# A change to a kernel

A Trainium2 kernel in raw Bass. Each change is traced through the code before it is run; then its result is given, and at the end why.

## The inputs

From the reference program:

~~~python
D_MODEL = 1024
BATCH = 1
SEQ = 256
DEPTH = 2
GRID_W = 64
CTX_LEN = 256
HEAD_DIM = 64
ATTN_HEADS = 8
KV_HEADS = 2
Q_PER_KV = ATTN_HEADS // KV_HEADS
ATTN_WIDTH = ATTN_HEADS * HEAD_DIM
KV_WIDTH = KV_HEADS * HEAD_DIM
WINDOW = 128
BLOCK = 128
FOURIER_GROUPS = 4
FOURIER_GROUP_DIM = 64
FOURIER_WIDTH = FOURIER_GROUPS * FOURIER_GROUP_DIM
CONV_GROUPS = 4
CONV_WIDTH = 256
CONV_TAPS = 3
MIX_WIDTH = ATTN_WIDTH + FOURIER_WIDTH + CONV_WIDTH
PROJ_SIZES = (ATTN_WIDTH, KV_WIDTH, KV_WIDTH, ATTN_WIDTH,
              FOURIER_WIDTH, FOURIER_WIDTH,
              CONV_WIDTH, CONV_WIDTH, CONV_WIDTH, CONV_WIDTH)
PROJ_WIDTH = 2 * ATTN_WIDTH + 2 * KV_WIDTH + 2 * FOURIER_WIDTH + 4 * CONV_WIDTH
ROPE_FREQS = HEAD_DIM // 4
ROPE_BASE = 10000.0
NORM_EPS = 1e-6
N_EVEN = (DEPTH + 1) // 2
N_ODD = DEPTH // 2
N_MOD = 9
D_FF = 2816
EPS = 1e-6
DA_HEADS = 4
DA_HD = 64
DA_VD = 2 * DA_HD
ML_HEADS = 4
ML_QK = 64
ML_V = 128
ML_CONV = 3
GLA_HEADS = 4
GLA_K = 128
CHUNK = 64
def setup_inputs(seed=0):
    out = dict(first_inputs(seed))
    for name, value in second_inputs(seed + 1).items():
        if name != "x":
            out[name + "_2"] = value
    return out
def setup_inputs(seed=0):
    import zlib
    import numpy as np
    out = dict(_drawn_inputs(seed))
    spreads = {}
    factors = {'b_mod': 3.092,
     'sink': 21.561,
     'conv_b': 8.0,
     'mlstm_conv_b_2': 3.831,
     'mlstm_norm_g_2': 3.322}
    for name, (base, spread) in spreads.items():
        noise = np.random.default_rng([zlib.crc32(name.encode()), seed]).standard_normal(out[name].shape)
        drawn = base * np.exp(spread * noise) if base else spread * noise
        out[name] = jnp.asarray(drawn.astype(out[name].dtype))
    for name, factor in factors.items():
        out[name] = (out[name] * factor).astype(out[name].dtype)
    return out
~~~

## The kernel

This version passes the check below. Parts that the changes do not touch are left out, as marked.

~~~python
import math
from contextlib import ExitStack
import numpy as np
import concourse.bass as bass
from concourse import mybir
F32 = mybir.dt.float32
U32 = mybir.dt.uint32
F32R = mybir.dt.float32r
ALU = mybir.AluOpType
ACT = mybir.ActivationFunctionType
AX = mybir.AxisListType
P = 128
D = 1024
KC = D // P
SEQ = 256
CTX = 256
NT = SEQ + CTX
TT = NT // P
# ... lines 19 to 31 left out
GLA_HEADS = 4
CHUNK = 64
LAM_INIT = 0.8 - 0.6 * math.exp(-0.3 * 0)
GLA_TAU = 16.0
STAGE = 2
RING = 4
DEEP = 4
LEAD = 3
# ... lines 40 to 96 left out
        self.kind, self.rises, self.kw, self.start = kind, rises, kw, {}
    def at(self, name, k=0):
        return self.start.get(name, 0) + k
# ... lines 100 to 114 left out
def plan():
    ph = []
    def add(kind, rises, **kw):
        ph.append(Phase(kind, rises, **kw))
# ... lines 119 to 125 left out
    def gemm(w, col0, n, evac, tok=(0, NT), src="h", ks=(KC,), row0=0, fed=True, peel=False, sumsq=None, hper=0, order=tuple(range(KC)), rises=None, **kw):
        per = 2 if evac == "tok" else len(ks)
        r = gemm_rises(n, per, evac, fed, sumsq, (tok[1] - tok[0]) // SEQ)
        for name, count in (rises or {}).items():
            r[name] = r.get(name, 0) + count
        host = None
        if hper:
            host, hosted = take(hper * (n // 4))
            r.update(hosted)
        add("gemm", r, hper=hper, host=host, order=order, w=w, col0=col0, n=n, evac=evac, tok=tok, src=src, ks=ks,
            per=per, step=2 if evac == "tok" else 4, row0=row0, fed=fed, peel=peel or not fed or sumsq == "resid", sumsq=sumsq, **kw)
# ... lines 137 to 159 left out
    for l in range(DEPTH):
        both = l < DEPTH - 1
        nt = NT if both else SEQ
        if l == 0:
# ... lines 164 to 168 left out
            gemm(("w_in", l), 0, 4, "copy", dst=0, hper=2)
            gemm(("w_in", l), 512, 4, "copy", dst=4, hper=2)
            gemm(("w_in", l), 1024, 6, "copy", dst=8, hper=4)
            add("gates", {"gates_done": 1}, nt=nt)
            gemm(("w_in", l), 1792, 8, "copy", dst=14, fed=False, hper=4)
            modvec(0, 0, (1,))
            modvec(0, 1, (0,))
        else:
            gemm(("w_in", l), 0, 4, "copy", tok=(0, nt), dst=0, extra="post_c",
                 rises={"rstd_ready": 1, "added": 4, "presq": 3, "pre_added": 2})
            gemm(("w_in", l), 768, 4, "copy", tok=(0, nt), dst=6, extra="sum_c", rises={"presq": 1, "ms_sum": 1, "rms_ready": 1, "diag_ready": 1})
            gemm(("w_in", l), 1280, 4, "copy", tok=(0, nt), dst=10, extra="pre_c", norm=(1, 0), first=0, done=(0, 0, 0),
                 rises={"rstd_ready": 1, "t_ready": 8, "hi_ready": 6, "h_ready": 4})
            add("gates", {"gates_done": 1}, nt=nt)
            gemm(("w_in", l), 1792, 4, "copy", tok=(0, nt), dst=14, extra="pre_c", norm=(1, 0), first=4, done=(8, 6, 4),
                 rises={"hi_ready": 2, "h_ready": 4})
            gemm(("w_in", l), 512, 2, "copy", dst=4)
            gemm(("w_in", l), 2304, 4, "copy", tok=(0, nt), dst=18, fed=False)
# ... lines 187 to 194 left out
        if both:
            gemm(("w_out", l), 0, 4, "post", tok=(0, nt), dst=0, l=l, sumsq="y", hper=4, order=OUT_ORDER, clear=True, adds=4,
                 rises={"sq_used": 4, "sums_clear": 1})
            host, hosted = take(4)
            add("cross", {**hosted, "unit_done": 4, "w_hi": 4, "w_ready": 4, "x_done": 4, **{f"bank_free{b}": 2 for b in range(4)}, "sq_ready": 8, "sq_used": 6,
                          "ms_sum": 3, "rms_ready": 3, "diag_ready": 3, "rstd_ready": 2, "added": 4, "presq": 4, "pre_added": 2, **HALF_H}, l=l, host=host)
        else:
            gemm(("w_out", l), 0, 4, "post", tok=(0, nt), dst=0, l=l, sumsq="y", hper=2, order=OUT_ORDER, clear=True, adds=4, extra="sum_ctx2", norm=(2, 0), first=-3, done=(0, 0, 0),
                 rises={"sq_used": 4, "sums_clear": 1, "ms_sum": 1, "rms_ready": 1, "diag_ready": 1, "rstd_ready": 1, "presq": 4, "pre_added": 2, "t_ready": 2})
            gemm(("w_out", l), 512, 4, "post", tok=(0, nt), dst=4, l=l, sumsq="y", order=OUT_ORDER, clear=False, adds=3, extra="pre_ctx2", norm=(2, 0),
                 first=1, done=(2, 0, 0), rises={"sq_used": 3, "t_ready": 6, "hi_ready": 8, "h_ready": 8})
            add("mask", {})
    for l in range(DEPTH):
        last = l == DEPTH - 1
        if l:
            modvec(1, l, (0, 1, 2))
        def ffn(i, nt, hpers):
            w = ("ffn_w_in_2", l, i)
            if (l, i) == (0, 0):
                add("head", {"unit_done": 4, "w_hi": 4, "w_ready": 4, "c_done": 2, **{f"bank_free{b}": 1 for b in range(4)}, "ms_sum": 2, "rms_ready": 2,
# ... lines 215 to 218 left out
            for half in range(2):
                if (l, i, half) == (0, 0, 0):
                    gemm(w, 2 * P, 2 * FH - 4, "swiglu", tok=(0, nt), dst=2, hper=hpers[0])
                    modvec(1, 0, (0,), (1,))
                else:
                    gemm(w, half * FH * P, 2 * FH, "swiglu", tok=(0, nt), dst=0, hper=hpers[2 * half])
                gemm(("ffn_w_out_2", l, i), 0, KC, "resid", tok=(0, nt), src="g", ks=(6, 5), row0=half * FH, l=l, g=2 * i,
                     sumsq="resid" if half else None, fed=not (last and i and half), peel=i and half, hper=hpers[2 * half + 1])
# ... lines 227 to 233 left out
        if l == 0:
            gemm(w, 0, 8, "copy", dst=0, hper=2)
            add("rotary", {"roped2": 1, "lam_e": 1}, half=0)
            gemm(w, 1024, 2, "tok", dst="vda")
            add("rotary", {"roped2": 1}, half=1)
            gemm(w, 1536, 4, "copy", dst=8, hper=2)
            add("presplit", {"small_hi": 1, "small_lo": 1, "lam_ready": 1}, l=l)
            gemm(w, 2048, 2, "tok", dst="vm")
            add("rows", {"gate_rows": 1, "gate_bias": 1, "gate_ln": 1, "rows_ready": 1})
            gemm(w, 2560, 4, "copy", dst=12, fed=False, hper=2)
# ... lines 244 to 247 left out
                         "att_T": 4, "mem_T": 4, "osig": 1, "mem_gated": 4, **out_rises}, l=l)
            gemm(("even_w_out_2", 0), 0, 8, "resid", l=l, g=1, sumsq="resid")
        else:
            add("presplit", {"small_hi": 1, "small_lo": 1}, l=l)
            gemm(w, 0, 4, "copy", tok=(0, SEQ), dst=0)
            add("decay_gates", {"lr_done": 1, "lr_sb": 1, "z_done": 8, "z_sb": 8})
# ... lines 254 to 263 stand in the diff
    norm("final", SEQ)
    add("store", {"out_T": 4, "out_sb": 4})
    total = {}
    for p in ph:
        p.start = dict(total)
        for k, v in p.rises.items():
            total[k] = total.get(k, 0) + v
    return ph, total
def build_program(nc, t, const, out):
    phases, total = plan()
    seen = {}
    with ExitStack() as stack:
        def sb(name, shape, dt=F32):
            return stack.enter_context(nc.sbuf_tensor(name, shape, dt))
        sizes = {"resid": KC * NT, "big": 24 * NT, "hT": KC * NT, "mixT": KC * NT, "vtok": TT * D + TT * ML_HEADS, "stage": STAGE * KC * P,
                 "scr": 2 * RING * KC * P, "modw": 2 * KC * SEG,
# ... lines 280 to 286 left out
        def over(name, base, at, shape, dt=F32):
            return nc.alloc_sbuf_tensor_at(name, shape, dt, offset=base_of[base] + 4 * at)
        resid = over("resid", "resid", 0, [P, KC, NT])
        big = over("big", "big", 0, [P, 24 * NT])
        big3 = big[:, :].rearrange("p (c n) -> p c n", n=NT)
        vtok = over("vtok", "vtok", 0, [P, TT, D])
        vda = over("vda", "vtok", 0, [P, TT, 4, P])
        vm = over("vm", "vtok", TT * 4 * P, [P, TT, 4, P + 1])
        hT = over("hT", "hT", 0, [P, KC, NT])
        mixT = over("mixT", "mixT", 0, [P, KC, NT])
        stage = over("stage", "stage", 0, [P, STAGE, KC, P])
        scr = over("scr", "scr", 0, [P, 2 * RING * KC * P])
        modw = over("modw", "modw", 0, [P, 2, KC, SEG])
        deep = over("deep", "modw", 0, [P, DEEP, KC, P])
        wgate_p = [over(f"wgate_{n}", "big", (20 + 2 * i) * NT, [P, KC, P], F32R) for i, n in enumerate(("hi", "lo"))]
        wlr_p = [over(f"wlr_{n}", at, 0, [P, KC, 64], F32R) for n, at in (("hi", "wfbd"), ("lo", "svec"))]
        h_hi = over("h_hi", "hT", 0, [P, KC, NT], F32R)
        h_lo = over("h_lo", "mixT", 0, [P, KC, NT], F32R)
        g_hi = over("g_hi", "big", 0, [P, 12, NT], F32R)
        g_lo = over("g_lo", "big", 12 * NT, [P, 12, NT], F32R)
        w_hi = over("w_hi", "scr", 0, [P, RING, KC, P], F32R)
        w_lo = over("w_lo", "scr", 4096, [P, RING, KC, P], F32R)
# ... lines 309 to 318 left out
        ps = stack.enter_context(nc.psum_tensor("ps", [P, 8, BANK], F32))
        epsc = sb("epsc", [P, 1])
        work = vtok[:, :, :].rearrange("p a d -> p (a d)")
# ... lines 322 to 335 left out
        small = sb("small", [P, 256])
# ... lines 337 to 339 left out
        wgla = sb("wgla", [64, GLA_HEADS * P])
        sems = {}
        def S(name):
            if name not in sems:
                sems[name] = stack.enter_context(nc.semaphore(name))
            return sems[name]
        def up(ins, name, times=1, by=1):
            seen[name] = seen.get(name, 0) + times * by
            return ins.then_inc(S(name), by)
# ... lines 349 to 356 left out
        first_deep = next(p.at("unit_done") for p in phases if p.kind == "gemm" and p.at("mod_rows") == total["mod_rows"] and p.kw["ks"] == (KC,))
        mod_full = [S(f"mod_full{s}") for s in range(2)]
        ident = C("ident")
# ... lines 360 to 383 left out
        def turns(eng, n, step, peel=False):
# ... lines 385 to 418 left out
        def sp_setup(eng, p):
            vectors(eng, rows1, ROWS1)
            eng.dma_start(ident, const[:, 0:P]).then_inc(S("rows_in"), 16)
# ... lines 422 to 453 left out
        def sp_segment(eng, p, i, per_turn, x):
# ... lines 455 to 464 left out
            eng.dma_start(modb[0:2, par, :], b[l:l + 1, cols].broadcast_to([2, SEG])).then_inc(mod_full[par], 16)
# ... lines 466 to 475 left out
        def sp_four(eng, p, w, cols, segments=False):
# ... lines 477 to 492 left out
        def sp_gemm(eng, p):
            k = p.kw
            w, ks, u0, per, step = weight(k["w"]), k["ks"], p.at("unit_done"), k["per"], k["step"]
# ... lines 496 to 498 left out
            for i, js, _ in turns(eng, k["n"], step):
                for j in js:
                    for s in range(per):
                        u = u0 + j * per + s
                        slot, full, _, again = arrival(u)
                        if u >= STAGE:
                            eng.wait_ge(S("w_ready"), i * (step * per) + (u - again + 1))
# ... lines 506 to 518 left out
        def sp_store(eng, p):
            for tile in range(2):
                for half in range(2):
                    eng.wait_ge(S("out_sb"), 2 * tile + half + 1)
                    eng.dma_start(out[tile * P:(tile + 1) * P, half * 512:half * 512 + 512],
                                  vtok[:, tile, half * 512:half * 512 + 512]).then_inc(S("out_written"), 16)
            eng.wait_ge(S("out_written"), 64)
        mm, tr = nc.tensor.matmul, nc.tensor.transpose
# ... lines 527 to 590 left out
        def pe_post_sums(eng, p, v, used, ready, k):
            eng.wait_ge(S("sq_used"), used)
            pe_half_sums(v, [sqsum[:, v * SEQ:(v + 1) * SEQ]], True, False)
            eng.wait_ge(S("sq_ready"), ready)
# ... lines 595 to 672 left out
        def pe_gemm(eng, p):
            k = p.kw
            a, b = k["tok"]
            ks, u0, per, step, evac = k["ks"], p.at("unit_done"), k["per"], k["step"], k["evac"]
# ... lines 677 to 679 left out
            def weights(i, u):
                eng.wait_ge(S("w_ready"), i * (step * per) + (u + 1))
# ... lines 682 to 812 left out
        def act_cross(eng, p):
            l, u0, used = p.kw["l"], p.at("unit_done"), p.at("sq_used")
            def keep(half, k):
                cols = slice(half * SEQ, (half + 1) * SEQ)
                eng.wait_ge(S("unit_done"), u0 + k + 1) if half else eng.wait_ge(S("x_done"), p.at("x_done", k + 1))
# ... lines 818 to 827 left out
            act(small[:, 212:213], epsc[:, :], ACT.Sqrt)
# ... lines 829 to 847 left out
        def act_head(eng, p):
            u0 = p.at("unit_done")
# ... lines 850 to 858 left out
            def gate(half, q):
                cols, bank = slice(half * SEQ, (half + 1) * SEQ), 2 * q + 1 - half
                eng.wait_ge(S("c_done"), p.at("c_done", q + 1)) if half else eng.wait_ge(S("unit_done"), u0 + 2 * q + 2)
# ... lines 862 to 884 left out
        def act_split(eng, u, i=0, turn=0, rounds=1):
            slot, full, arrived, _ = arrival(u, i, turn)
            eng.wait_ge(full, arrived)
            if u >= RING:
                eng.wait_ge(S("unit_done"), i * turn + (u - RING + 1))
            up(act(w_hi[:, u % RING], slot, ACT.Copy), "w_hi", rounds)
        def act_feed(eng, p, units=range(LEAD)):
            for s in units:
                act_split(eng, p.at("unit_done") + s)
        def act_high(p, c, x, nt, **kw):
            up(act(h_hi[:, c, 0:nt], x, ACT.Copy, **kw), "hi_ready")
        def act_presplit(eng, p):
# ... lines 897 to 899 left out
            eng.wait_ge(S("unit_done"), p.at("unit_done"))
            if p.kw["l"] == 0:
                eng.wait_ge(S("roped2"), p.at("roped2"))
                eng.wait_ge(S("lam_e"), p.at("lam_e"))
                up(act(small[:, 162:164], small[:, 160:162], ACT.Exp), "lam_ready")
            up(act(parts[0][:, :, :], w[:, :, :], ACT.Copy), "small_hi")
        def act_gemm(eng, p):
            k = p.kw
            a, b = k["tok"]
            n = b - a
            u0, per, step, evac = p.at("unit_done"), k["per"], k["step"], k["evac"]
            turn = per * step
            if p.at("decayed"):
                eng.wait_ge(S("decayed"), p.at("decayed"))
            for i, js, rounds in turns(eng, k["n"], step, peel=k["peel"]):
                for j in js:
                    for x in splits(p, i, j, rounds):
                        if rounds > 1:
# ... lines 918 to 925 stand in the diff
                        act(small[:, 212:213], epsc[:, :], ACT.Sqrt)
                    if evac == "swiglu" and j % 2 == 0:
                        eng.wait_ge(S("unit_done"), i * turn + (u0 + j + 1))
                        eng.wait_ge(S(f"bank_free{j + 1}"), p.at(f"bank_free{j + 1}") + i)
                        up(act(sg[:, j // 2, 0:n], ps[:, j, 0:n], ACT.Silu), f"bank_free{j}", rounds)
                    elif evac == "tok":
                        eng.wait_ge(S("unit_done"), i * turn + (u0 + 2 * j + 2))
                        up(act(tok_dst(k, i, j, 0), tok_out(j, 0), ACT.Copy), f"bank_free{2 * j}", rounds)
                    elif evac == "copy" and j % 2 and not k["sumsq"]:
                        eng.wait_ge(S("unit_done"), i * turn + (u0 + j + 1))
                        up(act(gemm_dst(k, i, j, n), ps[:, j, 0:n], ACT.Copy), f"bank_free{j}", rounds)
                    if evac == "post":
                        eng.wait_ge(S("unit_done"), u0 + j + 1)
                        act_square(eng, p, ps[:, j, 0:n], i, j, rounds)
                        for v in range(n // SEQ):
                            last = act_post_half(eng, p, k["l"], j, k["dst"] + j, v)
                        up(last, f"bank_free{j}")
                    elif k["sumsq"] and i * step + j == k["n"] - 1:
                        act(small[:, 212:213], epsc[:, :], ACT.Sqrt)
# ... lines 945 to 951 left out
                    elif k["sumsq"]:
# ... lines 953 to 959 left out
        def tok_dst(k, i, j, half):
            tiles = slice(2 * half, 2 * half + 2)
            if k["dst"] == "vtok":
                return vtok[:, tiles, bass.ds(i * (2 * SEQ) + (k["dst0"] + j) * SEQ, SEQ)].rearrange("p a (g n) -> p a g n", n=P)
            return {"vda": vda, "vm": vm}[k["dst"]][:, tiles, 2 * j:2 * j + 2, 0:P]
        def gemm_dst(k, i, j, n):
            return big[:, bass.ds(i * (4 * NT) + (k["dst"] + j) * NT, n)]
        def act_store(eng, p):
            for g in (1, 3):
                eng.wait_ge(S("out_T"), g + 1)
                eng.wait_ge(S("out_sb"), g)
                up(act(vtok[:, g // 2, (g % 2) * 512:(g % 2) * 512 + 512], ps[:, g, :], ACT.Copy), "out_sb")
        V = nc.vector
        def link(ins):
            chain["dve"] += 1
            ins.then_inc(S("dve_chain"), 1)
            nc.vector.wait_ge(S("dve_chain"), chain["dve"])
        def dve_setup(eng, p):
            for z in (svec[:, :, :, :], wfbd[:, :, :], modb[:, :, :], wgate[:, :, :], gateb[:, :], wlr[:, :, :]):
                V.memset(z, 0.0).then_inc(S("zeroed"), 1)
            V.memset(epsc[:, :], EPS).then_inc(S("eps_set"), 1)
            link(V.memset(ones[:, :], 1.0))
# ... lines 982 to 984 left out
        def dve_constants(eng, p):
# ... lines 986 to 989 left out
            link(V.tensor_scalar(nsink[:, :], sinkb[:, :], -1.0, None, ALU.mult))
# ... lines 991 to 1012 left out
        def dve_modvec(eng, p):
# ... lines 1014 to 1016 left out
            def gcol(at):
                return cols1[:, at:at + KC].unsqueeze(2).broadcast_to([P, KC, 2])
# ... lines 1019 to 1086 left out
        def dve_pre_half(eng, p, v, m, n, after_first=None):
# ... lines 1088 to 1115 left out
        def dve_head(eng, p):
# ... lines 1117 to 1128 left out
            def gated(half, q):
                cols, bank, n = slice(half * SEQ, (half + 1) * SEQ), 2 * q + 1 - half, 2 * (1 - half) + q + 1
                eng.wait_ge(S("sg_half"), p.at("sg_half", n))
                if half == 0:
                    eng.wait_ge(S("unit_done"), u0 + 2 * q + 2)
# ... lines 1134 to 1172 left out
        def dve_split(eng, u, i=0, turn=0, rounds=1):
            eng.wait_ge(S("w_hi"), i * turn + (u + 1))
            up(V.tensor_tensor(w_lo[:, u % RING], arrival(u)[0], w_hi[:, u % RING].bitcast(F32), ALU.subtract), "w_ready", rounds)
        def dve_feed(eng, p, units=range(LEAD)):
            for s in units:
                dve_split(eng, p.at("unit_done") + s)
        def dve_low(eng, p, n, c, nt):
            eng.wait_ge(S("hi_ready"), p.at("hi_ready", n + 1))
            up(V.tensor_tensor(h_lo[:, c, 0:nt], mixT[:, c, 0:nt], h_hi[:, c, 0:nt].bitcast(F32), ALU.subtract), "h_ready")
# ... lines 1182 to 1185 left out
        def dve_gemm(eng, p):
            k = p.kw
            a, b = k["tok"]
            n = b - a
            u0, per, step, evac = p.at("unit_done"), k["per"], k["step"], k["evac"]
            turn = per * step
            def evacuate(i, j, rounds):
                if evac == "post" or evac in ("copy", "swiglu") and (j % 2) != (evac == "swiglu"):
                    return
                eng.wait_ge(S("unit_done"), i * turn + (u0 + j * per + per))
                if evac == "swiglu":
# ... lines 1197 to 1199 left out
                    cols = bass.ds(i * (2 * NT) + (k["dst"] + j // 2) * NT, n)
# ... lines 1201 to 1205 left out
                elif evac == "resid":
                    gate = modA[2 + k["l"]][:, :, :, :].rearrange("p s c v -> p (s c v)")
                    for v in range(n // SEQ):
# ... lines 1209 to 1213 left out
                        if k["sumsq"] and i * step + j == k["n"] - 1 and (v + 1) * SEQ < n:
                            up(last, "half_evac")
                    up(last, f"bank_free{j}", rounds)
                elif evac == "tok":
# ... lines 1218 to 1220 left out
            for i, js, rounds in turns(eng, k["n"], step, peel=k["peel"]):
                for j in js:
                    seg = hosted(p, j, js)
                    if seg is not None:
                        dve_rows(eng, p, i, k["hper"], seg, rounds)
                    for x in splits(p, i, j, rounds):
                        if rounds > 1:
                            dve_split(eng, u0 + x, i, turn, rounds)
                        else:
                            dve_split(eng, u0 + i * turn + x)
# ... lines 1231 to 1236 stand in the diff
                        dve_extra(eng, p, j)
        def pool_sums(eng, p, n, items, step):
            if p.at("ms_sum"):
                eng.wait_ge(S("ms_sum"), p.at("ms_sum"))
            up(nc.gpsimd.memset(sqsum[:, :], 0.0), "sums_clear")
            eng.wait_ge(S("sums_clear"), p.at("sums_clear", 1))
            for i, js, rounds in turns(eng, items - 1, step):
                for j in js:
                    eng.wait_ge(S("sq_ready"), i * step + (p.at("sq_ready") + j + 1))
                    if p.at("sq_used") + j:
                        eng.wait_ge(S("sq_used"), i * step + (p.at("sq_used") + j))
# ... lines 1248 to 1251 left out
        def pool_add_square(eng, p, cols, slot, ready, used):
            eng.wait_ge(S("sq_ready"), ready)
# ... lines 1254 to 1262 left out
        def pool_cross(eng, p):
            ready, used = p.at("sq_ready"), p.at("sq_used")
            for k in range(3):
                pool_add_square(eng, p, slice(0, SEQ), k % 2, ready + k + 1, used + k)
            pool_add_square(eng, p, slice(SEQ, NT), 0, ready + 5, used + 3)
            pool_pairs(eng, p)
            for k in (1, 2):
                pool_add_square(eng, p, slice(SEQ, NT), k % 2, ready + 5 + k, used + 3 + k)
        def pool_head(eng, p):
            pool_pairs(eng, p)
        def pool_gemm(eng, p):
            k = p.kw
            if k["evac"] == "post":
                n = k["tok"][1] - k["tok"][0]
                if k.get("extra") == "sum_ctx2":
                    pool_pairs(eng, p)
                if k["clear"]:
                    eng.wait_ge(S("unit_done"), p.at("unit_done", 1))
# ... lines 1281 to 1283 left out
                for j in range(k["adds"]):
                    pool_add_square(eng, p, slice(0, n), j % 2, p.at("sq_ready", j + 1), p.at("sq_used", j))
            elif k.get("extra") == "post_c":
                pool_pairs(eng, p)
            elif p.kw["sumsq"]:
                eng.wait_ge(S("unit_done"), p.at("unit_done", 1))
                pool_sums(eng, p, p.kw["tok"][1] - p.kw["tok"][0], p.kw["n"], 4)
        def dve_store(eng, p):
            for g in (0, 2):
# ... lines 1293 to 1295 left out
                up(V.tensor_copy(vtok[:, g // 2, (g % 2) * 512:(g % 2) * 512 + 512], ps[:, g, :]), "out_sb")
# ... lines 1297 to 1301 left out
        def conv3(x, y, taps, w, bias, sets, done=None):
            x, y, tap0, tap2 = (z.rearrange("p (s n) -> p s n", s=sets) for z in (x, y) + taps)
            G.tensor_scalar(y, x, w[1], bias, ALU.mult, ALU.add)
# ... lines 1305 to 1307 left out
            ins = G.tensor_tensor(y[:, :, 0:SEQ - 1], y[:, :, 0:SEQ - 1], tap2[:, :, 1:SEQ], ALU.add)
            up(ins, done) if done else plink(ins)
        probs = vtok[:, :, P:P + 512]
        probsT = vtok[:, :, P + 512:P + 512 + 2 * P].rearrange("p b (s q) -> p s b q", s=2)
        dftU = scr[:, 4096:6144].rearrange("p (g k) -> p g k", k=512)
        dftF = scr[:, 6144:7168].rearrange("p (c n) -> p c n", n=NT)
        kswap, tapped = big3[:, 22, :], big3[:, 23, :]
        atok1 = hT[:, 0:4, :]
        nmx, nm, rsum, esink = (small[:, 32 * i:32 * i + 32] for i in range(4))
# ... lines 1317 to 1320 left out
        def pe_mix1(eng, p):
# ... lines 1322 to 1324 left out
            for a in range(TT):
                last = tr(ps[:, 4, a * P:(a + 1) * P], big3[:, 5, a * P:(a + 1) * P], ident)
# ... lines 1327 to 1405 left out
        def act_mix1(eng, p):
# ... lines 1407 to 1423 left out
            def exps(n):
# ... lines 1425 to 1428 left out
                up(act(probs[:, n % 4, 0:kt * P], ps[:, n % 4, 0:kt * P], ACT.Exp, bias=nm[:, n:n + 1], scale=HD ** -0.5,
                       accum_out=rsum[:, n:n + 1]), "probs_raw")
# ... lines 1431 to 1552 left out
        ssq = small[:, 168:200]
# ... lines 1554 to 1680 left out
        def act_even(eng, p):
            evacuated(eng, p)
            def exps(i):
# ... lines 1684 to 1687 left out
                for c in range(2):
                    n = 2 * i + c
                    b = 2 * (i % 3) + c
                    up(act(probs2[:, b, 0:kt * P], ps[:, b, 0:kt * P], ACT.Exp, bias=nm[:, n:n + 1], scale=HD ** -0.5,
                           accum_out=rsum[:, n:n + 1]), "probs_raw")
# ... lines 1693 to 1722 left out
            def square_mem(h):
                eng.wait_ge(S("mem_done"), p.at("mem_done", 2 * h + 2))
                for tile in range(TT):
# ... lines 1726 to 1728 left out
                    act(junk, mtok[:, tile, h, :], ACT.Square, accum_out=ssq[:, 16 + 4 * tile + h:17 + 4 * tile + h]).then_inc(S("act_chain"), 1)
# ... lines 1730 to 1792 left out
        def dve_even(eng, p):
# ... lines 1794 to 1816 left out
            link(V.scalar_tensor_tensor(small[:, 164:165], small[:, 163:164], -LAM_INIT, small[:, 162:163], ALU.add, ALU.subtract))
            link(V.tensor_scalar(small[:, 165:166], cols2[:, DIFF_G:DIFF_G + 1], 1.0 - LAM_INIT, None, ALU.mult))
# ... lines 1819 to 1826 left out
            def args(j):
# ... lines 1828 to 1830 left out
                up(V.scalar_tensor_tensor(dargs[:, j % 3].rearrange("p r a q -> p (r a) q"), ps[:, ROW_BANK[j % 3], :].rearrange("p (b q) -> p b q", q=P), -1.0,
                                          mmask[:, j % 2, 0, 0:P].unsqueeze(1).broadcast_to([P, TT, P]), ALU.mult, ALU.add), "args")
# ... lines 1833 to 1840 left out
            def memory(j):
# ... lines 1842 to 1848 left out
                link(V.scalar_tensor_tensor(dc, floor, HD ** 0.5, den, ALU.mult, ALU.max))
                link(V.scalar_tensor_tensor(dc, den, -1.0, dc, ALU.mult, ALU.max))
                link(V.reciprocal(dcol, dcol))
                if d == 0:
                    up(V.tensor_tensor(mtok[:, :, h, :].rearrange("p (b t) e -> p b t e", b=2), nd[:, :, :, 0:P],
                                       dc.unsqueeze(3).broadcast_to([P, 2, 2, P]), ALU.mult), "mem_done")
# ... lines 1855 to 1863 left out
            for j in range(8):
# ... lines 1865 to 1869 left out
                if j == 2:
                    dve_feed(eng, p, (0, 1))
                if j == 5:
                    dve_feed(eng, p, (2,))
            eng.wait_ge(S("roots"), p.at("roots", 1))
            up(V.reciprocal(ssq[:, 0:16], ssq[:, 0:16]), "rstds")
            memory(7)
            eng.wait_ge(S("roots"), p.at("roots", 2))
            up(V.reciprocal(ssq[:, 16:32], ssq[:, 16:32]), "rstds")
            eng.wait_ge(S("rstds"), p.at("rstds", 2))
            rs = ssq[:, 16:32].rearrange("p (t h) -> p t h", h=4)
            for h in range(ML_HEADS):
                m = mtok[:, :, h, :]
                up(V.tensor_tensor(m, m, rs[:, :, h].unsqueeze(2).broadcast_to([P, TT, P]), ALU.mult), "mem_normed")
            for h in range(DA_HEADS):
                eng.wait_ge(S("hi_ready"), p.at("hi_ready", h + 1))
                up(V.scalar_tensor_tensor(h_lo[:, h, :], ps[:, h, :], small[:, 165:166], h_hi[:, h, :].bitcast(F32), ALU.mult, ALU.subtract), "h_ready")
            eng.wait_ge(S("osig"), p.at("osig", 1))
            for h in range(ML_HEADS):
                eng.wait_ge(S("mem_T"), p.at("mem_T", h + 1))
                up(V.scalar_tensor_tensor(mixT[:, 4 + h, :], ps[:, 4 + h, :], cols2[:, ML_G + h:ML_G + h + 1], big3[:, 12 + h, :], ALU.mult, ALU.mult),
# ... lines 1891 to 1894 left out
        def pool_even(eng, p):
            evacuated(eng, p)
            up(G.memset(vm[:, :, :, P:P + 1], 1.0), "ones_set")
            for c in range(4):
                w = [cols2[:, MCONV_W + tap * 4 + c:MCONV_W + tap * 4 + c + 1] for tap in range(3)]
                conv3(big3[:, 8 + c, :], big3[:, 16 + c, :], (convt[:, 0, :], convt[:, 1, :]), w, cols2[:, MCONV_B + c:MCONV_B + c + 1], 2,
                      "conv_lin" if c == 3 else None)
            eng.wait_ge(S("rstds"), p.at("rstds", 1))
# ... lines 1903 to 1914 stand in the diff
        bend, blast, eblast = small[:, 0:8], small[:, 32:64], small[:, 64:96]
        STREAMS = [(d, h) for d in range(2) for h in range(GLA_HEADS)]
        def pe_decay_gates(eng, p):
            for name in ("bank_free4", "bank_free5", "bank_free6", "bank_free7", "mod_sum0", "mod_sum1", "mod_kept"):
                eng.wait_ge(S(name), p.at(name))
            up(narrow(eng, p, ps[0:64, 4, :], wlr_p), "lr_done")
            eng.wait_ge(S("lr_sb"), p.at("lr_sb", 1))
            for i, (d, h) in enumerate(STREAMS):
                if i >= 4:
                    eng.wait_ge(S("z_sb"), p.at("z_sb", i - 3))
                r = slice(32 * d, 32 * d + 16)
                up(mm(ps[:, 4 + i % 4, :], wgla[r, h * P:h * P + P], lrT[r, :], start=True, stop=True), "z_done")
        def pe_odd(eng, p):
            evacuated(eng, p)
            for i, (d, h) in enumerate(STREAMS):
                eng.wait_ge(S("ckd"), p.at("ckd", i + 1))
                if i >= 4:
                    eng.wait_ge(S("ckd_sb"), p.at("ckd_sb", i - 3))
                for a in range(2):
                    last = tr(ps[:, i % 4, a * P:a * P + P], ckd[:, i, a * P:a * P + P], ident)
                up(last, "ckd_T")
            for i, (d, h) in enumerate(STREAMS):
                eng.wait_ge(S("ckd_sb"), p.at("ckd_sb", i + 1))
                if i >= 4:
                    eng.wait_ge(S("st_sb"), p.at("st_sb", i - 3))
                for a in range(2):
                    last = mm(ps[:, 4 + i % 4, 0:SEQ], ckdT[:, i, a * P:a * P + P], vtok[:, 2 + a, h * SEQ:h * SEQ + SEQ], start=a == 0, stop=a == 1)
                up(last, "st_done")
            for i, (d, h) in enumerate(STREAMS):
# ... lines 1944 to 1951 stand in the diff
                              start=True, stop=True)
                up(last, "a_done")
            eng.wait_ge(S("xkd_sb"), p.at("xkd_sb", 8))
            eng.wait_ge(S("a_sb"), p.at("a_sb", 8))
            for i, (d, h) in enumerate(STREAMS):
# ... lines 1957 to 1977 stand in the diff
                    for a in range(2):
                        last = tr(ps[:, 4 + h, half * SEQ + a * P:half * SEQ + a * P + P], otok[:, a, h, half * P:half * P + P], ident)
                up(last, "o_T")
        def act_decay_gates(eng, p):
            eng.wait_ge(S("lr_done"), p.at("lr_done", 1))
            up(act(lrT, ps[0:64, 4, :], ACT.Copy), "lr_sb")
        def act_decays(eng, p, j):
            if p.kw["decays"] == "k" and j == 0:
                eng.wait_ge(S("z_sb"), p.at("z_sb"))
                for d in range(2):
                    alink(act(softplus[d], gates_of(d), ACT.Abs))
            if p.kw["decays"] == "k" and j in (1, 2):
                alink(act(softplus[j - 1], softplus[j - 1], ACT.Exp, scale=-1.0))
            if p.kw["decays"] == "k" and j == 3:
# ... lines 1992 to 2026 stand in the diff
        def dve_decay_gates(eng, p):
            for i in range(8):
                eng.wait_ge(S("z_done"), p.at("z_done", i + 1))
                up(V.tensor_scalar(big3[:, 16 + i, :], ps[:, 4 + i % 4, :], cols2[:, GLA_B + i:GLA_B + i + 1], None, ALU.add), "z_sb")
        def dve_decays(eng, p, j):
            d = p.kw["decays"]
            eng.wait_ge(S("la_ln"), p.at("la_ln"))
            for h in (2 * j, 2 * j + 1):
                i = 4 * d + h
                z = big3[:, 16 + i, :].rearrange("p (s n) -> p s n", s=2)
                link(V.scalar_tensor_tensor(z, z, 0.0, softplus[d][:, 2 * h:2 * h + 2, :], ALU.min, ALU.subtract))
                back = slice(None, None, -1) if d else slice(None)
                bc, bx = big3[:, 16 + i, SEQ:NT], big3[:, 16 + i, 0:SEQ]
                V.tensor_tensor_scan(bc[:, back], ones[:, 0:SEQ], bc[:, back], 0.0, ALU.mult, ALU.add)
                link(V.tensor_tensor_scan(bx[:, back], restart[:, d, :][:, back], bx[:, back], 0.0, ALU.mult, ALU.add))
                end = bc[:, 0:1] if d else bc[:, SEQ - 1:SEQ]
# ... lines 2043 to 2086 stand in the diff
                up(V.scalar_tensor_tensor(mixT[:, c, 0:SEQ], ps[:, 4 + c // 2, c % 2 * SEQ:c % 2 * SEQ + SEQ], cols2[:, GLA_G + c % 2:GLA_G + c % 2 + 1],
                                          big3[:, 8 + c, 0:SEQ], ALU.mult, ALU.mult), "o_gated")
                if c:
                    dve_low(eng, p, c - 1, c - 1, SEQ)
            dve_low(eng, p, KC - 1, KC - 1, SEQ)
        def pool_odd(eng, p):
            evacuated(eng, p)
            up(G.memset(amask, 0.0), "masked")
# ... lines 2095 to 2099 left out
        def _(eng):
            run(eng, {"cross": pool_cross, "head": pool_head, "squares": pool_squares, "gemm": pool_gemm, "mix1": pool_mix1, "even": pool_even, "odd": pool_odd})
        @block.sync
        def _(eng):
            run(eng, {"setup": sp_setup, "mask": sp_mask, "cross": sp_cross, "head": sp_head, "mod": sp_mod, "gemm": sp_gemm, "store": sp_store})
        @block.tensor
        def _(eng):
            run(eng, {"setup": pe_setup, "cross": pe_cross, "head": pe_head, "constants": pe_constants, "load": pe_load, "mod": pe_mod, "norm": pe_norm, "gemm": pe_gemm,
                      "mix1": pe_mix1, "rows": pe_rows_of_gates, "decay_gates": pe_decay_gates, "even": pe_even, "odd": pe_odd, "store": pe_store})
        @block.scalar
        def _(eng):
            run(eng, {"setup": act_setup, "cross": act_cross, "head": act_head, "load": act_load, "squares": act_squares, "feed": act_feed, "presplit": act_presplit, "gates": act_gates, "rows": act_rows_of_gates, "decay_gates": act_decay_gates, "norm": act_norm, "gemm": act_gemm,
                      "mix1": act_mix1, "even": act_even, "odd": act_odd, "store": act_store})
        @block.vector
        def _(eng):
            run(eng, {"setup": dve_setup, "cross": dve_cross, "head": dve_head, "constants": dve_constants, "load": dve_load, "feed": dve_feed, "presplit": dve_presplit, "rotary": dve_rotary, "rows": dve_rows_of_gates, "decay_gates": dve_decay_gates, "mod": dve_mod, "modvec": dve_modvec, "norm": dve_norm,
                      "gemm": dve_gemm, "mix1": dve_mix1, "even": dve_even, "odd": dve_odd, "store": dve_store})
    for name, n in total.items():
        assert seen.get(name, 0) == n, (name, seen.get(name, 0), n)
# ... lines 2119 to 2159 left out
~~~

## The check

Each version is built for the chip and then run in the instruction-level simulator with its race detector on. The run must end, and the outputs must be finite and agree with the reference within bounds. A version can fail by a data race, a semaphore race, a deadlock, NaN or inf, wrong values, a read of memory that it has not written, or a refusal by the build. The simulator fills memory that was never written with NaN and refuses most reads of bytes that still belong to an earlier tile.

## Change 1, to the kernel above

~~~diff
--- before.py
+++ after.py
@@ -254,10 +254,11 @@
             gemm(w, 512, 4, "copy", dst=4, decays="k", rises={"la_ln": 1})
             gemm(w, 1024, 2, "tok", dst="vtok", dst0=0, decays=0, rises={"la_ln": 1, "decayed": 4})
             gemm(w, 1536, 2, "tok", dst="vtok", dst0=2, decays=1, rises={"decayed": 4})
-            gemm(w, 2048, 8, "copy", tok=(0, SEQ), dst=8, fed=False)
-            add("odd", {"cums": 8, "c_exp": 8, "ckd": 8, "ckd_T": 8, "ckd_sb": 8, "st_done": 8, "st_sb": 8, "masked": 1,
-                        "x_exp": 8, "e_exp": 1, "x_in": 8, "xkd_T": 8, "xkd_sb": 8, "a_done": 8, "a_sb": 8,
-                        "u_done": 24, "u_sb": 24, "o_done": 4, "r_silu": 1, "o_sq": 8, "o_roots": 1, "o_normed": 4, "o_T": 4,
+            gemm(w, 2048, 8, "copy", tok=(0, SEQ), dst=8, fed=False, decays="x",
+                 rises={"c_exp": 8, "k_exp": 8, "cums": 8, "x_exp": 7, "q_exp": 7, "ckd": 7, "k_in": 7})
+            add("odd", {"x_exp": 1, "q_exp": 1, "ckd": 1, "k_in": 1, "ckd_T": 8, "ckd_sb": 8, "st_done": 8, "st_sb": 8, "masked": 1,
+                        "e_exp": 1, "x_in": 8, "q_in": 8, "xkd_T": 8, "xkd_sb": 8, "a_done": 8, "a_sb": 8,
+                        "u_done": 24, "u_sb": 24, "o_done": 8, "r_silu": 1, "o_sq": 8, "o_roots": 1, "o_normed": 4, "o_T": 4,
                         "o_gated": 8, **out_rises}, l=l)
             gemm(("odd_w_out_2", 0), 0, 8, "resid", tok=(0, SEQ), l=l, g=1, sumsq="resid")
         ffn(1, SEQ if last else NT, (0, 0, 0, 0) if last else (2, 4, 2, 0))
@@ -918,8 +919,10 @@
                             act_split(eng, u0 + x, i, turn, rounds)
                         else:
                             act_split(eng, u0 + i * turn + x)
-                    if "decays" in k:
+                    if k.get("decays") in ("k", 0, 1):
                         act_decays(eng, p, j)
+                    if k.get("decays") == "x":
+                        act_stream(eng, p, i * step + j)
                     if k.get("extra") == "sum_ctx2" and j == 0:
                         for q in range(4):
                             act_pair_square(eng, p, 1, q)
@@ -1231,6 +1234,8 @@
                     evacuate(i, j, rounds)
                     if k.get("decays") in (0, 1):
                         dve_decays(eng, p, j)
+                    if k.get("decays") == "x":
+                        dve_stream(eng, p, i * step + j)
                     if seg is not None:
                         dve_cols(eng, p, i, k["hper"], seg, rounds)
                     if "extra" in k:
@@ -1903,12 +1908,11 @@
             rs = ssq[:, 0:16].rearrange("p (t h) -> p t h", h=4)
             up(G.tensor_tensor(atok, atok, rs.unsqueeze(3).broadcast_to([P, TT, 4, P]), ALU.mult), "att_normed")
         lrT = diag[0:64, :]
-        ckd = scr[:, 512:2560].rearrange("p (i n) -> p i n", n=SEQ)
-        ckdT = scr[:, 2560:4608].rearrange("p (i n) -> p i n", n=SEQ)
-        state = scr[:, 4608:6656].rearrange("p (i n) -> p i n", n=SEQ)
+        ckd = big3[:, 16:24, SEQ:NT]
+        ckdT = scr[:, 3072:5120].rearrange("p (i n) -> p i n", n=SEQ)
+        state = big3[:, 16:24, SEQ:NT]
         amask = big3[:, 8:16, SEQ:NT]
         otok = big[:, 16 * NT:20 * NT].rearrange("p (a h e) -> p a h e", a=2, h=GLA_HEADS)
-        ojunk = big[:, 20 * NT:20 * NT + SEQ]
         softplus = [big3[:, 8:16, SEQ:NT], big3[:, 8:16, 0:SEQ]]
         def gates_of(d):
             return big3[:, 16 + 4 * d:20 + 4 * d, :].rearrange("p c (s n) -> p (c s) n", s=2)
@@ -1944,8 +1948,9 @@
                 eng.wait_ge(S("x_in"), p.at("x_in", i + 1))
                 eng.wait_ge(S("xkd_sb"), p.at("xkd_sb", i - 3)) if i >= 4 else eng.wait_ge(S("ckd_sb"), p.at("ckd_sb", 8))
                 for a in range(2):
-                    last = tr(ps[:, i % 4, a * P:a * P + P], hT[:, i, a * P:a * P + P], ident)
+                    last = tr(ps[:, i % 4, a * P:a * P + P], hT[:, i, SEQ + a * P:SEQ + a * P + P], ident)
                 up(last, "xkd_T")
+                eng.wait_ge(S("q_in"), p.at("q_in", i + 1))
                 eng.wait_ge(S("a_sb"), p.at("a_sb", i - 3)) if i >= 4 else eng.wait_ge(S("st_sb"), p.at("st_sb", 8))
                 for a in range(2):
                     last = mm(ps[:, 4 + i % 4, a * P:a * P + P], mixT[:, i, SEQ + a * P:SEQ + a * P + P], mixT[:, i, a * P:a * P + P],
@@ -1957,21 +1962,27 @@
                 for a in range(2):
                     mm(ps[:, h, a * SEQ:a * SEQ + SEQ], amask[:, i, a * P:a * P + P], vtok[:, a, h * SEQ:h * SEQ + SEQ],
                        start=d + a == 0, stop=False, skip_group_check=True)
+            def rows_of(d, st):
+                c = 3 - st if d else st
+                return c, slice(64 * (c % 2), 64 * (c % 2) + 64), c // 2
             for st in range(4):
-                for i, (d, h) in enumerate(STREAMS):
-                    c = 3 - st if d else st
-                    r, a, n = slice(64 * (c % 2), 64 * (c % 2) + 64), c // 2, 8 * st + i
+                for h in range(GLA_HEADS):
+                    m = 4 * st + h
                     if st:
-                        eng.wait_ge(S("u_sb"), p.at("u_sb", n - 7))
-                    last = mm(ps[r, h, a * SEQ:a * SEQ + SEQ], mixT[:, i, c * CHUNK:c * CHUNK + CHUNK], state[:, i, :],
-                              start=False, stop=True, skip_group_check=True)
+                        eng.wait_ge(S("u_sb"), p.at("u_sb", 2 * (m - 4) + 2))
+                    for d in range(2):
+                        c, r, a = rows_of(d, st)
+                        last = mm(ps[r, h, a * SEQ:a * SEQ + SEQ], mixT[:, 4 * d + h, c * CHUNK:c * CHUNK + CHUNK], state[:, 4 * d + h, :],
+                                  start=False, stop=True, skip_group_check=True)
+                        if st == 3:
+                            up(last, "o_done")
                     if st < 3:
-                        if n >= 4:
-                            eng.wait_ge(S("u_sb"), p.at("u_sb", n - 3))
-                        up(mm(ps[:, 4 + n % 4, 0:SEQ], hT[r, i, SEQ + a * P:SEQ + a * P + P], vtok[r, a, h * SEQ:h * SEQ + SEQ],
-                              start=True, stop=True), "u_done")
-                    elif d:
-                        up(last, "o_done")
+                        if m >= 2:
+                            eng.wait_ge(S("u_sb"), p.at("u_sb", 2 * (m - 2) + 2))
+                        for d in range(2):
+                            c, r, a = rows_of(d, st)
+                            up(mm(ps[:, 4 + 2 * (h % 2) + d, 0:SEQ], hT[r, 4 * d + h, a * P:a * P + P], vtok[r, a, h * SEQ:h * SEQ + SEQ],
+                                  start=True, stop=True), "u_done")
             for h in range(GLA_HEADS):
                 eng.wait_ge(S("o_normed"), p.at("o_normed", h + 1 if h < 2 else 4))
                 for half in range(2):
@@ -1992,35 +2003,39 @@
                 up(act(softplus[0], softplus[0], ACT.Ln, bias=1.0), "la_ln")
             if p.kw["decays"] == 0 and j == 0:
                 up(act(softplus[1], softplus[1], ACT.Ln, bias=1.0), "la_ln")
+        def act_x_exps(p, i):
+            b = big3[:, 16 + i, 0:SEQ]
+            up(act(hT[:, i, SEQ:NT], hT[:, i, SEQ:NT], ACT.Exp), "x_exp")
+            up(act(b, b, ACT.Exp, scale=1.0 / GLA_TAU), "q_exp")
+        def act_stream(eng, p, i):
+            if i == 0:
+                eng.wait_ge(S("decayed"), p.at("decayed"))
+                eng.wait_ge(S("unit_done"), p.at("unit_done"))
+            up(act(ckd[:, i, :], ckd[:, i, :], ACT.Exp, bias=bend[:, i:i + 1], scale=-1.0 / GLA_TAU), "c_exp")
+            up(act(mixT[:, i, SEQ:NT], big3[:, 16 + i, 0:SEQ], ACT.Exp, scale=-1.0 / GLA_TAU), "k_exp")
+            if i:
+                eng.wait_ge(S("cums"), p.at("cums", i))
+                act_x_exps(p, i - 1)
         def act_odd(eng, p):
             evacuated(eng, p)
             eng.wait_ge(S("decayed"), p.at("decayed"))
-            for i in range(8):
-                up(act(ckd[:, i, :], big3[:, 16 + i, SEQ:NT], ACT.Exp, bias=bend[:, i:i + 1], scale=-1.0 / GLA_TAU), "c_exp")
+            eng.wait_ge(S("cums"), p.at("cums"))
+            act_x_exps(p, 7)
             for i in range(8):
                 eng.wait_ge(S("ckd_T"), p.at("ckd_T", i + 1))
                 up(act(ckdT[:, i, :], ps[:, i % 4, 0:SEQ], ACT.Copy), "ckd_sb")
-            for i in range(8):
-                b = big3[:, 16 + i, 0:SEQ]
-                act(mixT[:, i, 0:SEQ], b, ACT.Exp, scale=1.0 / GLA_TAU)
-                act(mixT[:, i, SEQ:NT], b, ACT.Exp, scale=-1.0 / GLA_TAU)
-                eng.wait_ge(S("cums"), p.at("cums", i + 1))
-                up(act(hT[:, i, 0:SEQ], hT[:, i, 0:SEQ], ACT.Exp), "x_exp")
             up(act(eblast, blast, ACT.Exp), "e_exp")
             for i in range(8):
                 eng.wait_ge(S("xkd_T"), p.at("xkd_T", i + 1))
-                up(act(hT[:, i, SEQ:NT], ps[:, i % 4, 0:SEQ], ACT.Copy), "xkd_sb")
+                up(act(hT[:, i, 0:SEQ], ps[:, i % 4, 0:SEQ], ACT.Copy), "xkd_sb")
+            act_feed(eng, p)
             up(act(big3[:, 8:16, 0:SEQ], big3[:, 8:16, 0:SEQ], ACT.Silu), "r_silu")
+            act(small[:, 212:213], epsc[:, :], ACT.Sqrt)
             for h in range(GLA_HEADS):
-                eng.wait_ge(S("o_done"), p.at("o_done", h + 1))
-                for a in range(2):
-                    n = 2 * h + a
-                    if n:
-                        eng.wait_ge(S("o_sq"), p.at("o_sq", n))
-                    up(act(ojunk, ps[:, h, a * SEQ:a * SEQ + SEQ], ACT.Square, accum_out=ssq[:, n:n + 1]), "o_sq")
+                eng.wait_ge(S("o_done"), p.at("o_done", 2 * h + 2))
+                up(act(big3[:, 20 + h, 0:SEQ], ps[:, h, 0:SEQ], ACT.Square, accum_out=ssq[:, 2 * h:2 * h + 1]), "o_sq")
             eng.wait_ge(S("o_sq"), p.at("o_sq", 8))
             up(act(ssq[:, 0:8], ssq[:, 0:8], ACT.Sqrt, scale=1.0 / (2 * P), bias=epsc[:, :]), "o_roots")
-            act_feed(eng, p)
             for c in range(KC):
                 eng.wait_ge(S("o_gated"), p.at("o_gated", c + 1))
                 act_high(p, c, mixT[:, c, 0:SEQ], SEQ)
@@ -2043,44 +2058,63 @@
                 ends = bx.rearrange("p (c k) -> p c k", k=CHUNK)[:, :, 0 if d else CHUNK - 1]
                 V.tensor_scalar(blast[:, 4 * i:4 * i + 4], ends, 1.0 / GLA_TAU, None, ALU.mult)
                 up(V.tensor_scalar(bend[:, i:i + 1], end, 1.0 / GLA_TAU, None, ALU.mult), "decayed")
+        def dve_keys(eng, p, i, ready):
+            h = i % 4
+            eng.wait_ge(S("c_exp"), p.at("c_exp", ready))
+            up(V.tensor_tensor(ckd[:, i, :], ckd[:, i, :], big3[:, 4 + h, SEQ:NT], ALU.mult), "ckd")
+            eng.wait_ge(S("k_exp"), p.at("k_exp", ready))
+            up(V.tensor_tensor(mixT[:, i, SEQ:NT], big3[:, 4 + h, 0:SEQ], mixT[:, i, SEQ:NT], ALU.mult), "k_in")
+        def dve_stream(eng, p, i):
+            if i == 0:
+                eng.wait_ge(S("decayed"), p.at("decayed"))
+                eng.wait_ge(S("unit_done"), p.at("unit_done"))
+            bx = big3[:, 16 + i, 0:SEQ]
+            up(V.scalar_tensor_tensor(hT[:, i, SEQ:NT].rearrange("p (c k) -> p c k", k=CHUNK), bx.rearrange("p (c k) -> p c k", k=CHUNK),
+                                      -1.0 / GLA_TAU, blast[:, 4 * i:4 * i + 4].unsqueeze(2).broadcast_to([P, 4, CHUNK]),
+                                      ALU.mult, ALU.add), "cums")
+            if i:
+                dve_keys(eng, p, i - 1, i)
         def dve_odd(eng, p):
             evacuated(eng, p)
-            eng.wait_ge(S("decayed"), p.at("decayed"))
-            for i in range(8):
-                bx = big3[:, 16 + i, 0:SEQ]
-                up(V.scalar_tensor_tensor(hT[:, i, 0:SEQ].rearrange("p (c k) -> p c k", k=CHUNK), bx.rearrange("p (c k) -> p c k", k=CHUNK),
-                                          -1.0 / GLA_TAU, blast[:, 4 * i:4 * i + 4].unsqueeze(2).broadcast_to([P, 4, CHUNK]),
-                                          ALU.mult, ALU.add), "cums")
-            for i, (d, h) in enumerate(STREAMS):
-                eng.wait_ge(S("c_exp"), p.at("c_exp", i + 1))
-                up(V.tensor_tensor(ckd[:, i, :], ckd[:, i, :], big3[:, 4 + h, SEQ:NT], ALU.mult), "ckd")
+            dve_keys(eng, p, 7, 0)
+            def queries(i):
+                h = i % 4
+                eng.wait_ge(S("x_exp"), p.at("x_exp", i - 6))
+                up(V.tensor_tensor(hT[:, i, SEQ:NT], big3[:, 4 + h, 0:SEQ], hT[:, i, SEQ:NT], ALU.mult), "x_in")
+                eng.wait_ge(S("q_exp"), p.at("q_exp", i - 6))
+                up(V.scalar_tensor_tensor(mixT[:, i, 0:SEQ], big3[:, h, 0:SEQ], P ** -0.5, big3[:, 16 + i, 0:SEQ], ALU.mult, ALU.mult), "q_in")
+            queries(0)
+            queries(1)
             for i in range(8):
                 eng.wait_ge(S("st_done"), p.at("st_done", i + 1))
                 up(V.tensor_copy(state[:, i, :], ps[:, 4 + i % 4, 0:SEQ]), "st_sb")
+                if i + 2 < 8:
+                    queries(i + 2)
             eng.wait_ge(S("masked"), p.at("masked", 1))
-            for i, (d, h) in enumerate(STREAMS):
-                eng.wait_ge(S("x_exp"), p.at("x_exp", i + 1))
-                V.scalar_tensor_tensor(mixT[:, i, 0:SEQ], big3[:, h, 0:SEQ], P ** -0.5, mixT[:, i, 0:SEQ], ALU.mult, ALU.mult)
-                V.tensor_tensor(mixT[:, i, SEQ:NT], big3[:, 4 + h, 0:SEQ], mixT[:, i, SEQ:NT], ALU.mult)
-                up(V.tensor_tensor(hT[:, i, 0:SEQ], big3[:, 4 + h, 0:SEQ], hT[:, i, 0:SEQ], ALU.mult), "x_in")
             for i, (d, h) in enumerate(STREAMS):
                 eng.wait_ge(S("a_done"), p.at("a_done", i + 1))
                 up(V.copy_predicated(amask[:, i, :].rearrange("p (a q) -> p a q", a=2),
                                      gmask[:, d, :].bitcast(U32).unsqueeze(1).broadcast_to([P, 2, P]),
                                      ps[:, 4 + i % 4, 0:SEQ].rearrange("p (a q) -> p a q", a=2)), "a_sb")
+            dve_feed(eng, p)
             eng.wait_ge(S("e_exp"), p.at("e_exp", 1))
             for st in range(3):
-                for i, (d, h) in enumerate(STREAMS):
-                    c, n = 3 - st if d else st, 8 * st + i
-                    eng.wait_ge(S("u_done"), p.at("u_done", n + 1))
-                    up(V.scalar_tensor_tensor(state[:, i, :], state[:, i, :], eblast[:, 4 * i + c:4 * i + c + 1], ps[:, 4 + n % 4, 0:SEQ],
-                                              ALU.mult, ALU.add), "u_sb")
+                for h in range(GLA_HEADS):
+                    eng.wait_ge(S("u_done"), p.at("u_done", 2 * (4 * st + h) + 2))
+                    for d in range(2):
+                        i, c = 4 * d + h, 3 - st if d else st
+                        up(V.scalar_tensor_tensor(state[:, i, :], state[:, i, :], eblast[:, 4 * i + c:4 * i + c + 1], ps[:, 4 + 2 * (h % 2) + d, 0:SEQ],
+                                                  ALU.mult, ALU.add), "u_sb")
+            for h in range(GLA_HEADS):
+                eng.wait_ge(S("o_done"), p.at("o_done", 2 * h + 2))
+                link(V.tensor_copy(big3[:, 16 + h, 0:SEQ], ps[:, h, SEQ:NT]))
+                up(V.tensor_tensor_reduce(big3[:, 20 + h, SEQ:NT], big3[:, 16 + h, 0:SEQ], big3[:, 16 + h, 0:SEQ], 1.0, 0.0, ALU.mult, ALU.add,
+                                          ssq[:, 2 * h + 1:2 * h + 2]), "o_sq")
             eng.wait_ge(S("o_roots"), p.at("o_roots", 1))
             link(V.reciprocal(ssq[:, 0:8], ssq[:, 0:8]))
             for h in range(GLA_HEADS):
                 up(V.tensor_tensor(otok[:, :, h, :], ps[:, h, :].rearrange("p (a e) -> p a e", a=2),
                                    ssq[:, 2 * h:2 * h + 2].unsqueeze(2).broadcast_to([P, 2, SEQ]), ALU.mult), "o_normed")
-            dve_feed(eng, p)
             eng.wait_ge(S("r_silu"), p.at("r_silu", 1))
             for c in range(KC):
                 eng.wait_ge(S("o_T"), p.at("o_T", c // 2 + 1))
~~~

### Trace

**Step 1. Hunks in order.**
- Plan: the 2048 gemm gets `decays="x"` and rises of 8 (`c_exp`, `k_exp`, `cums`) and 7 (`x_exp`, `q_exp`, `ckd`, `k_in`). `odd` keeps 1 each of `x_exp`, `q_exp`, `ckd`, `k_in`. `q_in` is new with 8, and `o_done` becomes 8.
- `act_gemm`: `act_decays` is restricted to "k", 0, 1, and `act_stream` is called for "x".
- `dve_gemm`: `dve_stream` is called after `evacuate`.
- Aliases: `ckd` and `state` become `big3[:, 16:24, SEQ:NT]`, `ckdT` becomes scr 3072:5120, and `ojunk` goes.
- `pe_odd`, second loop: transposes read `hT` columns SEQ:NT, and a `q_in` wait is added.
- `pe_odd`, state loop: reordered by head, banks `4 + 2 * (h % 2) + d`, `u_done` 24, `o_done` 8.
- `act_odd`: the exps move out, xkd goes to `hT` 0:SEQ, the feed comes earlier, and squares cover only the first half.
- `dve_odd`: adds `dve_keys`, `dve_stream`, `queries`, an earlier feed, and squares of the second half by `tensor_tensor_reduce`.

**Step 2. Rise counts.** With step 4 and n 8, `i * step + j` runs 0 to 7.
- `act_stream` raises `c_exp` and `k_exp` 8 times. `act_x_exps(p, i - 1)` runs for i = 1..7, giving 7 each; `act_odd` adds `act_x_exps(p, 7)`.
- `dve_stream` raises `cums` 8 times, and `dve_keys` 7 times for `ckd` and `k_in`; `dve_odd` adds stream 7.
- `u_done` is 3·4·2 = 24, `o_done` is 4·2 = 8, and `o_sq` is 4 + 4.

The final `seen` assertion is therefore met, provided the turns are unrolled. `fed=False` sets `peel`, but the body of `turns` is left out.

**Step 3. Does the stream overwrite anything that the running gemm reads?** The gemm reads `h_hi` and `h_lo`, which lie over `hT` and `mixT`, at tok (0, SEQ). The stream writes only `hT[:, i, SEQ:NT]` and `mixT[:, i, SEQ:NT]`. The earlier full-width readers have ended because both engines at i = 0 wait for `S("unit_done")` at `p.at("unit_done")`. The regions are disjoint, so this is no race.

**Step 4. In-place exps.** For i = 1, ACT writes `big3[:, 16, 0:SEQ]` through `q_exp`. The DVE read of those bytes is `cums` of stream 0, and ACT waits `p.at("cums", 1)` = 1. For i = 7, stream 6 is written after `cums` 7. Stream 7 follows `p.at("cums")` = 8 in `act_odd`. `c_exp` rewrites `big3[16+i, SEQ:NT]` after `decayed`, so bc and `bend` are final.

**Step 5. `dve_keys` waits.** Within the gemm the starts are 0: i = 1 waits `c_exp` 1 and `k_exp` 1 for stream 0, and i = 7 waits 7 for stream 6. In `odd`, `dve_keys(eng, p, 7, 0)` waits `p.at("c_exp", 0)` = 8. The keys in `big3[4+h]` come from an older gemm, whose ACT-evacuated banks the PE reused under `bank_free` before the units waited for here. These waits all have matching producers.

**Step 6. `queries`.** `p.at("x_exp", i - 6)` starts from 7 in `odd`: i = 0 gives 1, i = 3 gives 4, i = 7 gives 8. The offset -6 exists exactly because the start has moved to 7. The same holds for `q_exp`.

**Step 7. Was every other wait on a split counter shifted?** `Phase.at` returns `self.start.get(name, 0) + k`, and `plan` sets `p.start = dict(total)` before adding the phase's own rises. At `odd`, `start["ckd"]` is therefore 7, from the 2048 gemm. The consumer in `pe_odd` is printed as

`eng.wait_ge(S("ckd"), p.at("ckd", i + 1))`

and belongs to the first transpose loop. Is it in any hunk? The alias hunk ends with the after-file shifted by +4 lines, and the next hunk is headed `-1944,8 +1948,9`, again +4. Nothing between them changed, so the line stands as printed.

By hand:
- i = 0: waits 7 + 1 = 8. This is reached after `dve_keys(eng, p, 7, 0)` in `dve_odd`.
- i = 1: waits 9.
- i = 4: waits 12.
- i = 7: waits 15.

The increments of `ckd` number 7 in `dve_stream` and 1 in `dve_odd`. The total is 8, and the `seen` assertion itself enforces that number. No instruction can raise it to 9.

**Step 8. Who is stuck?** PE issues the transposes of stream 0, raises `ckd_T` once, and stops at the second wait. ACT gets past `p.at("ckd_T", 1)`, writes `ckdT` 0, and stops at `ckd_T` 2. DVE performs `queries(0)` and `queries(1)` and stops at `st_done` 1, which PE has not reached. None of these can raise `ckd`. No engine has another path forward, so the stop occurs on every schedule.

**Step 9. Remaining places, briefly.**
- `state` shares bytes with `ckd`; its write waits `st_done`, which follows every ckd transpose in PE order.
- ACT's early feed overwrites scr only after `xkd_T` 8, past the PE reads of `ckdT`. DVE's feed follows `a_done` 8, likewise past them.
- A third `act_split` that needs DVE's first `w_ready` would find DVE able to reach its feed, since `a_done` needs only the `xkd_sb` copies issued before ACT's feed.
- In the state loop, m = 0 and 1 use banks 4/5 and 6/7, and m = 2 waits `u_sb` 2 before reusing 4/5. The last trip with st < 3, m = 11, waits `u_sb` 20.
- The square of `ps[:, h, SEQ:NT]` on DVE and that of `ps[:, h, 0:SEQ]` on ACT both wait only `o_done` 2h + 2. They touch one bank h at possibly the same time. The Trainium skill's PSUM page counts a ScalarE read against a VectorE read of one bank and quadrant as a collision. This is a possible fault, but it lies behind the stopped PE.
- This `tensor_tensor_reduce` takes SBUF operands only; its builder is not printed, so its acceptance is not judged.

**Step 10. Weighing.** Two faults stand. The bank sharing between the squares comes after `o_done`, which is never raised. The `ckd` wait for 9 against a total of 8 is certain and comes first, near the start of `pe_odd`. The build's own count should agree, so the program is expected to build, run through the streamed gemm, and then stop with PE waiting on `ckd`. The forecast is a deadlock.

Verdict before the run: it deadlocks (chance of passing: 3 in 100).

### Result

The version deadlocked.

~~~text
DeadlockException: Deadlock detected!
simulate(): machine quiescent with 41 timeline(s) still parked — deadlock:
  core 0 I-10284: parked on SemWait { wait: SyncWait { sync_type: semaphore, id: 211, ant_name: Some("ckd"), wait_mode: sem_ge_imm, wait_value: Some(9), wait_reg: None }, receive_overhead_ns: 29 }
  core 0 I-13854: parked on SemWait { wait: SyncWait { sync_type: semaphore, id: 213, ant_name: Some("ckd_T"), wait_mode: sem_ge_imm, wait_value: Some(2), wait_reg: None }, receive_overhead_ns: 8 }
[cut]
~~~

## Trying a fix

Step 7 found this fault: the park on `ckd` at 9 is its i = 1 wait, above the total of 8, and `ckd_T` at 2 is ACT's wait in step 8. The other 39 timelines are cut. The wait needs offset `i - 6`, as `queries` has.

~~~diff
--- before.py
+++ after.py
@@ -1932,5 +1932,5 @@
             evacuated(eng, p)
             for i, (d, h) in enumerate(STREAMS):
-                eng.wait_ge(S("ckd"), p.at("ckd", i + 1))
+                eng.wait_ge(S("ckd"), p.at("ckd", i - 6))
                 if i >= 4:
                     eng.wait_ge(S("ckd_sb"), p.at("ckd_sb", i - 3))
~~~

The waits become 1 to 8, one per stream in the order DVE raises them, so each transpose follows its own product and all eight can be met. No total changes. The other printed waits on split counters already allow for the new starts. Risks left are faults the stop hid: the two engines squaring halves of one PSUM bank, `tensor_tensor_reduce` at run time, and the reused bytes of `ckd` and `state`. The last looks ordered, so a pass is more likely than not. Chance of passing: 77 in 100.

The patched version failed with a data race.

~~~text
PsumBankConflict: PSUM bank conflict (core 0): Activation READ(ps) and the earlier DVE READ(ps) both use PSUM bank 0, partitions 0-31, and nothing orders them: the earlier instruction is DVE instruction #1771 and engine Activation is only synchronized with DVE instructions through #1766. Two engines may not access one 2048-byte PSUM bank within the same 32-partition quadrant at the same time, reads included and whether or not their bytes overlap (here partitions 0-127 on DVE and 0-127 on Activation): the bank is one single-ported RAM per partition and the hardware does not arbitrate. On trn2 the NEFF runs to completion and NRT reports TRAINIUM_NC_ERROR_TYPE_PSUM_COLLISION (NRT_EXEC_COMPLETED_WITH_ERR, code 1004), a colliding read can return corrupted data and a colliding Activation or DVE write is mostly dropped; measured for every pairing of a PE write, an Activation read or write and a DVE read or write in one block, clean across quadrants and across banks. Order the two with a semaphore wait, or put them on different banks. (neuron-cc's scheduler fences such pairs, in a pass conco
~~~

### A second try, on top of the first

The first fault is gone: the run is past the `ckd` wait, and the bank sharing that step 9 named now shows. DVE reads `ps[:, 0, SEQ:NT]` with `tensor_copy`, and ACT reads `ps[:, 0, 0:SEQ]` with its `Square`. Both wait only for `o_done` at 2. That orders each after PE, but not one after the other. The end of the message is cut. The change set this off by moving the second halves to DVE; before it, ACT squared both. The same pair meets on banks 1, 2 and 3. A repair that leaves the two reads on two engines and one bank must order them. `o_sq` can do it without a new semaphore: DVE waits for 2h + 1, and ACT waits for 2h before head h. Ordering DVE alone would leave its waits ambiguous, as both engines raise `o_sq`.

~~~diff
--- before.py
+++ after.py
@@ -2034,4 +2034,6 @@
             for h in range(GLA_HEADS):
                 eng.wait_ge(S("o_done"), p.at("o_done", 2 * h + 2))
+                if h:
+                    eng.wait_ge(S("o_sq"), p.at("o_sq", 2 * h))
                 up(act(big3[:, 20 + h, 0:SEQ], ps[:, h, 0:SEQ], ACT.Square, accum_out=ssq[:, 2 * h:2 * h + 1]), "o_sq")
             eng.wait_ge(S("o_sq"), p.at("o_sq", 8))
@@ -2108,4 +2110,5 @@
             for h in range(GLA_HEADS):
                 eng.wait_ge(S("o_done"), p.at("o_done", 2 * h + 2))
+                eng.wait_ge(S("o_sq"), p.at("o_sq", 2 * h + 1))
                 link(V.tensor_copy(big3[:, 16 + h, 0:SEQ], ps[:, h, SEQ:NT]))
                 up(V.tensor_tensor_reduce(big3[:, 20 + h, SEQ:NT], big3[:, 16 + h, 0:SEQ], big3[:, 16 + h, 0:SEQ], 1.0, 0.0, ALU.mult, ALU.add,
~~~

ACT raises `o_sq` to 2h + 1, DVE copies and raises it to 2h + 2, and ACT takes the next head. The raises alternate strictly, so each count names one event and no cycle arises. The total stays 8. Later DVE reads of banks 0 to 3 follow `o_roots`, so they are ordered as well. The remaining risks are the first completed `tensor_tensor_reduce` of the `odd` phase and anything after it, which no run of this version has shown. Chance of passing: 82 in 100.

The patched version passed the check.

The pass confirms both hunks together: the waits on `ckd` can be met, and nothing later fails in the simulator; the patched version was not run on a chip. With DVE's wait alone, 2h + 1 would still imply ACT's head h, because DVE has raised `o_sq` at most h times by then. But from h = 1 on, ACT's raise for head h + 1 would be ordered neither after that wait nor after DVE's raise for head h - 1, which the wait counts. ACT's wait removes that race on the counter, and gives up the overlap with DVE's previous head. A separate counter for ACT's squares would spare it; no run tested that.

## Why change 1 failed

The first rule comes from the code: `at` adds `self.start.get(name, 0)`, so a phase-relative wait is offset by every earlier phase's rises. Before the change `odd` owned all eight rises of `ckd` and started at 0, so `i + 1` named the right ones. A chip would hang too, because the Trainium skill's hang page lists an unsatisfiable semaphore wait as a cause (not run).

The second rule is the one on the Trainium skill's PSUM page: two engines may not access one bank and quadrant together, reads and disjoint columns included. A shared wait on a third engine orders each reader after it, and leaves the readers unordered with each other. Before the change ACT alone squared both halves, and DVE's later reads followed `o_roots`. On a chip, overlapping reads can raise the collision error and return wrong data.

The trace in hindsight. The forecast was right. Step 7 decided it: start 7, waits 8, 9, 12 and 15 for i = 0, 1, 4 and 7, against a total of 8. Step 8's park of ACT is confirmed by the message.

One claim in step 9 is false: "`a_done` needs only the `xkd_sb` copies issued before ACT's feed". PE also waits there for `x_in`, `q_in`, `ckd_sb`, and `st_sb` or `a_sb`.

Step 1 calls the loop with the `hT` transposes and the `q_in` wait the second loop of `pe_odd`; it is the third. Step 3's "writes only" leaves out the stream's writes to `big3[:, 16 + i, :]`, which step 4 takes up.

Step 2 on `turns` and step 5 on `bank_free` rested on left-out lines.

Step 9's "possible fault" proved real: once PE got past `ckd`, the check refused the two unordered reads of bank 0. The patched version keeps `tensor_tensor_reduce` and passes, so the build accepts it and its results agree within bounds.

To carry over. When part of a counter's increments moves into an earlier phase, recompute every wait written relative to the phase start, on all engines and in unchanged lines too, and compare the largest with the counter's total. When work on one PSUM bank and 32-partition quadrant is split between two engines, order the two with each other, not only after the producer.
